# A change to a kernel

A Trainium2 kernel in Tile. Each change is traced through the code before it is run; then its result is given, and at the end why.

## The inputs

From the reference program:

~~~python
D_MODEL = 1024
BATCH = 1
SEQ = 512
DEPTH = 2
GRID_W = 64
CTX_LEN = 256
N_EVEN = (DEPTH + 1) // 2
N_ODD = DEPTH // 2
MLA_HEADS = 8
MLA_Q_RANK = 384
MLA_KV_RANK = 256
MLA_NOPE = 64
MLA_ROPE = 32
MLA_V = 64
MLA_QK = MLA_NOPE + MLA_ROPE
GQA_HEADS = 8
GQA_KV_HEADS = 2
GQA_DIM = 64
EVEN_SPLITS = (MLA_Q_RANK, MLA_KV_RANK, MLA_ROPE, GQA_HEADS * GQA_DIM,
               GQA_KV_HEADS * GQA_DIM, GQA_KV_HEADS * GQA_DIM)
EVEN_IN = sum(EVEN_SPLITS)
EVEN_MIX = MLA_HEADS * MLA_V + GQA_HEADS * GQA_DIM
MLSTM_HEADS = 8
MLSTM_QK = 64
MLSTM_V = 128
MLSTM_CONV = 3
MLSTM_CHUNK = 64
ODD_SPLITS = (2 * MLSTM_HEADS * MLSTM_QK, MLSTM_HEADS * MLSTM_V, MLSTM_HEADS * MLSTM_V, 4 * MLSTM_HEADS)
ODD_IN = sum(ODD_SPLITS)
D_FF = 2816
FFN_CONV = 3
Q_BLOCK = 128
ROPE_THETA = 10000.0
EPS = 1e-6
CHUNK = 64
N_A_LAYERS = DEPTH // 2
N_B_LAYERS = DEPTH - N_A_LAYERS
D_RNN = D_MODEL
N_LRU_BLOCKS = 8
LRU_BLOCK = D_RNN // N_LRU_BLOCKS
CONV_WIDTH = 4
LRU_C = 8.0
N_HEADS = 8
def setup_inputs(seed=0):
    out = dict(first_inputs(seed))
    for name, value in second_inputs(seed + 1).items():
        if name != "x":
            out[name + "_2"] = value
    return out
def setup_inputs(seed=0):
    import zlib
    import numpy as np
    out = dict(_drawn_inputs(seed))
    spreads = {}
    factors = {'norm1_g': 3.262,
     'ffn_conv_b': 7.068,
     'mla_qa_g': 8.0,
     'mla_kva_g': 7.062,
     'mla_q_g': 8.0,
     'mla_k_g': 8.0,
     'gqa_q_g': 8.0,
     'gqa_k_g': 8.0,
     'ml_conv_b': 7.579,
     'ml_out_g': 2.991,
     'ffn1_norm_2': 4.966,
     'ffn2_norm_2': 5.804,
     'mix_norm_2': 3.497,
     'rec_b_a_2': 8.0,
     'rec_b_x_2': 8.0,
     'kv_norm_2': 4.44,
     'k_norm_2': 8.0,
     'q_norm_2': 8.0,
     'lambda_q1_2': 6.787,
     'lambda_q2_2': 12.041,
     'sub_norm_2': 131.707}
    for name, (base, spread) in spreads.items():
        noise = np.random.default_rng([zlib.crc32(name.encode()), seed]).standard_normal(out[name].shape)
        drawn = base * np.exp(spread * noise) if base else spread * noise
        out[name] = __import__('jax').numpy.asarray(drawn.astype(out[name].dtype))
    for name, factor in factors.items():
        out[name] = (out[name] * factor).astype(out[name].dtype)
    return out
~~~

## The kernel

This version passes the check below. Parts that the changes do not touch are left out, as marked.

~~~python
import math
from contextlib import ExitStack
import numpy as np
import concourse.bacc as _bacc
import concourse.bass as bass
import concourse.tile as tile
from concourse import mybir
from concourse.bass_utils import run_bass_kernel_spmd
from concourse.masks import make_identity
F32 = mybir.dt.float32
F32R = mybir.dt.float32r
AF = mybir.ActivationFunctionType
# ... lines 13 to 16 left out
P = 128
D = 1024
NK = 8
T = 512
TC = 256
TT = T + TC
# ... lines 23 to 37 left out
def colblock(w, c0, n=P):
    return w[:, c0:c0 + n].rearrange("(k p) n -> p k n", p=P)
class Stream:
# ... lines 41 to 43 left out
        self.st, self.hl = {}, {}
    def add(self, key, ap, raw=False):
        self.req.append((key, ap, raw))
# ... lines 47 to 49 left out
        t = self.pool.tile([P, 1024], F32, tag="ws", bufs=self.nst, name=f"ws{j}")
        v = t[:, :a * b].rearrange("p (a b) -> p a b", b=b)
        self.nc.sync.dma_start(v, ap)
        self.st[j] = (t, a, b)
# ... lines 54 to 74 left out
    def advance(self, i, held):
        last = min(i - held + self.nhl - (1 if held else 2), len(self.req) - 1)
# ... lines 77 to 81 left out
    def get(self, key, held=0, lazy=False):
        i = self.i
        assert self.req[i][0] == key, (self.req[i][0], key)
        self.i += 1
        if lazy:
            assert i < self.ns
        else:
            self.advance(i, held)
        return self.hl.pop(i)
class Kernel:
    def __init__(self, tc, I, es):
        self.tc, self.nc, self.I, self.es = tc, tc.nc, I, es
        nc = self.nc
        self.cp = es.enter_context(tc.tile_pool(name="cp", bufs=1))
# ... lines 96 to 102 left out
        self.dp = es.enter_context(tc.tile_pool(name="dp", bufs=1, space=DRAM))
        self.ws = Stream(nc, self.wp, 3, 4)
        self.ada_plan, self.ada_run = [], []
# ... lines 106 to 108 left out
    def pool(self, name, side=None):
        s = ExitStack()
        p = s.enter_context(self.tc.tile_pool(name=name, bufs=1, side=side))
        return s, p
    def psum(self, **bufs):
        if self.psx is not None:
            self.psx.close()
        self.psx = ExitStack()
        self.ps = self.psx.enter_context(self.tc.tile_pool(name=self.nm("ps"), bufs=1, space=PSUM))
        self.pbufs = bufs or dict(E=1, M=2)
    def bank(self, tag):
        p, n = (self.ps2, 2) if tag == "D" else (self.ps, self.pbufs[tag])
        return p.tile([P, 2, 512] if tag in "DET" else [P, 512], F32, tag=tag, bufs=n, name=self.nm(tag))
    def dbl(self):
        self.nd += 1
        return self.bank("E" if "E" in self.pbufs and self.nd % 3 == 0 else "D")
    def mps(self):
# ... lines 126 to 131 stand in the diff
        make_identity(nc, self.ident)
        self.ones = cp.tile([P, P], F32, name="ones")
        nc.vector.memset(self.ones, 1.0)
        self.mhalf = cp.tile([P, 32], F32, name="mhalf")
        nc.vector.memset(self.mhalf, -0.5)
    def vectors(self):
# ... lines 138 to 141 left out
        row = P
        o = 0
        for name, n in VECS:
# ... lines 145 to 150 left out
            done = 0
            while done < n:
                if row == P:
# ... lines 154 to 158 left out
                    row = 0
# ... lines 160 to 169 left out
    def vcols(self, first):
        nc = self.nc
        for t, c0, n in self.vgroups[:1] if first else self.vgroups[1:]:
            q = self.mps()
            nc.tensor.transpose(q[:, :n], t[:n, :], self.ident[:n, :n])
            nc.vector.tensor_copy(self.VC[:, c0:c0 + n], q[:, :n])
    def v(self, name, i, n=1):
        o = self.vo[name] + i
        return self.VC[:, o:o + n]
# ... lines 179 to 185 left out
    def split(self, hi, lo, src, eng="v", scale=None):
        nc = self.nc
        if scale is None:
            nc.scalar.activation(hi, src, AF.Copy)
            (nc.vector if eng == "v" else nc.gpsimd).tensor_tensor(lo, src, hi, ALU.subtract)
        else:
            nc.scalar.activation(hi, src, AF.Copy, scale=scale)
            nc.vector.scalar_tensor_tensor(lo, src, scale, hi.bitcast(F32), ALU.mult, ALU.subtract)
    def fm(self, outs, w, x, nk=NK, k0=0, kw=0, first=True, last=True):
# ... lines 195 to 222 left out
    def rcols(self, acc, nt, eps=EPS, dim=D, tag="M"):
# ... lines 224 to 250 left out
    def deferred(self, gname, g0, eps=EPS):
# ... lines 252 to 255 left out
        d.acc = self.p512.tile([P, T], F32, tag="acc", bufs=1, name=self.nm("acc"))
# ... lines 257 to 284 left out
    def down512(self, key, gi, hs, scale, on_x=None):
# ... lines 286 to 304 left out
    def swiglu(self, key, d, on_x):
# ... lines 306 to 308 left out
        for gi, (m0, nm) in enumerate(GROUPS):
            for m in range(m0, m0 + nm):
# ... lines 311 to 313 left out
                if d.rB is None:
                    self.stat1(d)
                w = self.ws.get((key, "u", m))
                self.fm([(q[:, 1], sl)], w, d.x)
                if d.rB is None:
# ... lines 319 to 324 left out
                hs[m] = self.htiles()
                self.split(hs[m][0], hs[m][1], b)
# ... lines 327 to 339 stand in the diff
                a, z = k == 0, (j == nreq - 1 and kk == kc - 1)
                for t, o in zip(tiles, outs):
                    s = slice(t * P, (t + 1) * P)
                    nc.tensor.matmul(o, xh[:, off + k, s], wh[:, kk], start=a, stop=False)
                    nc.tensor.matmul(o, xh[:, off + k, s], wl[:, kk], start=False, stop=False)
                    nc.tensor.matmul(o, xl[:, off + k, s], wh[:, kk], start=False, stop=z)
            self.ada(ada)
    def plan_nat(self, key, w, c0, n, kc, hooks={}, ada=0):
        nk = w.shape[0] // P
        for j in range(nk // kc):
            if j in hooks:
                hooks[j]()
            self.ws.add((key, j), w[j * kc * P:(j + 1) * kc * P, c0:c0 + n].rearrange("(k p) n -> p k n", p=P))
            self.plan_ada(ada)
    def rec_consts(self):
# ... lines 355 to 357 left out
        y, w, s, s2, acc, e = t
# ... lines 359 to 377 left out
        I, ws = self.I, self.ws
# ... lines 379 to 406 left out
    def wout_end(self, key, x, evac, last=None):
# ... lines 408 to 416 left out
    def rec(self, d, on_x):
# ... lines 418 to 420 left out
        R = rp.tile([P, NK, T], F32, name="R")
        X = rp.tile([P, NK, T], F32, name="X")
# ... lines 423 to 425 left out
        A = p5.tile([P, NK, T], F32, tag="al", bufs=2, name="A")
# ... lines 427 to 472 left out
        after = {4: (0,), 5: (1,), 6: (2,),7:(3,),8:(4,),9:(5,), 10: (6, 7)}
# ... lines 474 to 567 left out
        I = self.I
# ... lines 569 to 575 left out
    def kv(self, d):
        nc, I = self.nc, self.I
        es, kp = self.pool("kp", "right")
        self.Kd = self.dp.tile([T, 16, 2, 64], F32, name="Kd")
# ... lines 580 to 582 left out
        raw, late = {}, []
# ... lines 584 to 603 left out
        hooks = {}
        for key in (("wk", 0), ("wk", 1), ("wv", 0), ("wv", 1)):
# ... lines 606 to 618 left out
            if key[0] == "wk":
                hooks = {t: lambda h=h, t=t: key_step(h, t) for t in range(4)}
            elif h == 0:
                late[-1][0]()
                hooks = {i: f[1] for i, f in enumerate(late)}
        es.close()
    def lam_consts(self):
        nc, cp, I = self.nc, self.cp, self.I
# ... lines 627 to 644 left out
        I = self.I
# ... lines 646 to 648 left out
    def diff(self, d, on_x):
        nc, I = self.nc, self.I
# ... lines 651 to 653 left out
        sc = ap.tile([P, 4, 16], F32, name="qsc")
# ... lines 655 to 660 left out
        kn, V, O = {}, {}, {}
        def load_v(h):
            V[h] = ap.tile([P, 4, P], F32, tag="dv", bufs=2, name=self.nm("dv"))
# ... lines 664 to 675 left out
        st = [dict() for h in range(8)]
# ... lines 677 to 698 left out
        units = [(h, i) for h in range(8) for i in range(4)]
        U = [dict(W=(i + 1) * P) for h, i in units]
        def S_(u):
# ... lines 702 to 709 left out
        def X(u):
# ... lines 711 to 722 left out
        def R(u):
# ... lines 724 to 729 left out
        def Tr(u):
# ... lines 731 to 734 left out
        def Cp(u):
# ... lines 736 to 738 left out
        def PV(u):
# ... lines 740 to 746 left out
        def Ev(u):
            h, i = units[u]
            if i == 0:
                O[h] = ap.tile([P, 4, P], F32, tag="do", bufs=2, name=self.nm("do"))
            nc.scalar.activation(O[h][:, i], U[u].pop("o"), AF.Copy, scale=U[u].pop("r")[:, 0:1])
        def piece(h, p, b):
# ... lines 753 to 761 left out
        def preT(u):
# ... lines 763 to 767 left out
        def preH(u):
            for src, hi, lo in U[u].get("pre", ()):
                nc.scalar.activation(hi, src, AF.Copy)
        def preL(u):
# ... lines 772 to 785 left out
        def n4(h):
            st[h]["f"] = b = self.bank("B")
            for t in range(4):
                nc.tensor.transpose(b[:, t * P:(t + 1) * P], O[h][:, t], self.ident)
        def n5h(h):
            nc.scalar.activation(hl[0][:, h], st[h]["f"], AF.Copy, scale=g)
        def n5l(h):
            nc.vector.scalar_tensor_tensor(hl[1][:, h], st[h].pop("f"), g, hl[0][:, h].bitcast(F32), ALU.mult,
                                           ALU.subtract)
        def last(f):
            return lambda u: f(units[u][0]) if units[u][1] == 3 else None
        def first(p):
            for src, hi, lo in piece(0, p, self.mps()):
                nc.scalar.activation(hi, src, AF.Copy)
# ... lines 800 to 806 stand in the diff
                nc.vector.scalar_tensor_tensor(r2, d.r[:, :4], 1.0 / 64, d.r[:, :4], ALU.mult, ALU.mult)
                nc.vector.tensor_scalar(r8, d.r[:, :4], 0.125, None, ALU.mult)
            for t in range(4):
# ... lines 810 to 813 left out
                else:
                    nc.scalar.activation(q, src, AF.Copy)
# ... lines 816 to 822 left out
        self.psum(A=1, B=2, V=1)
        preT(-1)
        S_(0)
        preH(-1)
        preL(-1)
        def bg(u):
            if u < 8:
# ... lines 830 to 838 stand in the diff
            nc.vector.tensor_tensor(self.xT[:, n], q, self.xT[:, n], ALU.add)
            on_x(n)
# ... lines 841 to 843 left out
    def ada_consts(self):
# ... lines 845 to 848 left out
        self.S4 = cp.tile([P, 8, 4], F32R, name="S4")
        self.split(self.S4[:, :, 0:2], self.S4[:, :, 2:4], self.S2)
        self.fold = cp.tile([4, 2], F32, name="fold")
        nc.vector.tensor_tensor(self.fold, self.ident[0:4, 0:2], self.ident[0:4, 2:4], ALU.add)
# ... lines 853 to 902 stand in the diff
        return self.A[layer][:, i, who:who + 1]
    def scale_cols(self, layer, piece, gname, name):
        t = self.cp.tile([P, 8, 2], F32, name=name)
        g = self.v(gname, layer * 8, 8).unsqueeze(2).to_broadcast([P, 8, 2])
        self.nc.vector.scalar_tensor_tensor(t, self.A[layer][:, piece * 8:piece * 8 + 8], 1.0, g, ALU.add, ALU.mult)
        return t
    def parts(self, ctx):
        r = [(0, slice(0, T), lambda n: self.xT[:, n])]
        if ctx:
            r.append((1, slice(T, TT), lambda n: self.cT[:, n]))
        return r
    def halves(self, ctx):
        if ctx:
            return self.parts(True)
# ... lines 917 to 920 left out
    def mod_sq(self, part, n):
        nc = self.nc
        who, s, x = part
        acc = self.acc[:, s]
# ... lines 925 to 932 left out
        for p, part in enumerate(self.halves(ctx)):
# ... lines 934 to 936 left out
                q = (self.mps() if p and i < 2 else self.bank("D")[:, 0])[:, :w]
# ... lines 938 to 947 left out
    def plan_cffn(self, layer, ada=()):
        self.ada_jobs(*ada)
        I = self.I
# ... lines 951 to 965 left out
    def cffn(self, layer, x, ctx, on_x, z, znext):
# ... lines 967 to 970 left out
        key = ("cf", layer)
        for gi, (m0, nm) in enumerate(GROUPS):
            for m in range(m0, m0 + nm):
                q = self.dbl()
                if ctx:
                    c = [self.mps()] if m else [self.mps(), self.bank("A")]
                    c = [c[i % len(c)][:, i * TC:(i + 1) * TC] for i in range(2)]
                jobs = []
                for i, kk in enumerate(("cg", "cu")):
                    outs = [(q[:, i], lat)]
                    if ctx:
                        outs.append((c[i], cs))
                    elif m == 0:
                        outs = [(q[:, i, h[1]], h[1]) for h in self.halves(False)]
# ... lines 985 to 1006 left out
    def cdown(self, layer, gi, hs, ctx, on_x, znext):
# ... lines 1008 to 1010 left out
        key = ("cf", layer)
# ... lines 1012 to 1017 left out
        split = gi == 3 and znext is not None
        parts = self.parts(ctx)
        for n in range(NK - NLAST if split else NK):
            w = self.ws.get((key, "d", gi, n))
            q = self.dbl()
            outs = [(q[:, i, :s.stop - s.start], s) for i, (who, s, x) in enumerate(parts)]
            mm(w, outs)
            for p, (o, _) in zip(parts, outs):
                self.add_to(p, n, o, layer, 5)
                if gi == 3:
                    on_x(p, n)
        if split:
            w = [self.ws.get((key, "d", gi, NK - NLAST + i), i) for i in range(NLAST)]
            self.last_ones(ctx, lambda i, s, q: mm(w[i], [(q, s)]), lambda p, n, q: self.add_to(p, n, q, layer, 5),
                           znext, on_x)
    def x_tile(self, t):
# ... lines 1034 to 1041 stand in the diff
        r = pool.tile([P, 6], F32, name="xr")
        q = {}
        def sq(t):
            h = raw[:, t].rearrange("p (u n) -> p u n", u=2)
# ... lines 1046 to 1048 left out
            m = self.tmp(2, tag="mb", bufs=3)
            nc.vector.tensor_tensor(m[:, 0:1], ss[:, t, 0:1], ss[:, t, 1:2], ALU.add)
            nc.vector.tensor_scalar(m[:, 0:1], m[:, 0:1], 1.0 / D, EPS, ALU.mult, ALU.add)
            nc.gpsimd.tensor_tensor(r[:, t:t + 1], m[:, 0:1], self.mhalf[:, 0:1], ALU.pow)
        def tr(t):
            nc.vector.tensor_scalar(raw[:, t], raw[:, t], r[:, t:t + 1], None, ALU.mult)
            q[t] = self.dbl().rearrange("p a b -> p (a b)")
            for n in range(NK):
                nc.tensor.transpose(q[t][:, n * P:(n + 1) * P], raw[:, t, n * P:(n + 1) * P], self.ident)
        def cp(t):
            if t % 2:
                nc.vector.tensor_copy(raw[:, t], q.pop(t))
            else:
# ... lines 1062 to 1104 stand in the diff
            for lag, f in stages:
                if 0 <= u - lag < n:
                    f(u - lag)
            if tail is not None and u >= n:
                tail(u - n)
    @staticmethod
    def finals(units, fin):
        last = len(set(t for _, t in units)) - 1
        def once(f):
            def g(u):
                if units[u][1] == last:
                    f(units[u][0])
            return g
        return tuple((5 + i, once(f)) for i, f in enumerate(fin))
# ... lines 1119 to 1125 stand in the diff
        kr6 = pC.tile([P, 6, 32], F32, name="kr6")
        esO, pO = self.pool("attO", "right")
        O = pO.tile([P, 6, D], F32, name="attO")
        esG, pG = self.pool("attG", "right")
        G = pG.tile([P, 6, 512], F32, name="rawG")
        G2 = pG.tile([P, 6, 256], F32, name="rawG2")
        scG = pG.tile([P, 6, 8], F32, name="scG")
        M2 = pG.tile([P, 6, 256], F32, name="rawM2")
        esD, pD = self.pool("attD", "right")
        Kd = pD.tile([P, 6, 2, 2, 64], F32, name="gkd")
        esM, pM = self.pool("attM", "right")
        M = pM.tile([P, 6, 384], F32, name="rawM")
        es7, p7 = self.pool("p7", "left")
        x = (p7.tile([P, NK, TT], F32R, name="x7h"), p7.tile([P, NK, TT], F32R, name="x7l"))
        for t in range(6):
            nc.sync.dma_start(O[:, t], self.x_tile(t))
        self.consts()
        self.vcols(True)
        self.ada_consts()
        self.start(x, O, pM)
# ... lines 1146 to 1149 left out
        g_gq = self.bcast(I["gqa_q_g"][0], 64, "ggq", pD)
        g_gk = self.bcast(I["gqa_k_g"][0], 64, "ggk", pD)
        tq = self.rope_loads(pD, "rope64_c", "rope64_s", 64, 4, "tq")
# ... lines 1153 to 1158 stand in the diff
            self.headms(q, 8, 64, ss[:, :8])
# ... lines 1160 to 1166 stand in the diff
                a = self.tmp(512, tag="tb").rearrange("p (h n) -> p h n", n=64)
                self.rope(a, qv, tq[0][:, t], tq[1][:, t], 2, "ta", out2=qv)
                a = self.tmp(512, tag="tb")[:, 0:128].rearrange("p (h n) -> p h n", n=64)
                self.rope(a, kv, tk[0][:, t], tk[1][:, t], 2, "ta", out2=kv)
# ... lines 1171 to 1178 stand in the diff
            self.rope_gain(tk, g_gk, 2)
            self.rope_gain(tmq, g_mq[:, 64:96], 2)
            self.rope_gain(tmk, g_mk[:, 64:96], 2)
        ss = pC.tile([P, 6, 2], F32, name="lss")
        r = pC.tile([P, 6, 2], F32, name="lr")
        LM, LN = (M, M2), (384, 256)
        def lstat(t, i):
            s = self.tmp(512, tag="sq")
            nc.scalar.activation(s[:, :LN[i]], LM[i][:, t], AF.Square, accum_out=ss[:, t, i:i + 1])
        def lnorm(i):
            self.powm(r[:, :, i], ss[:, :, i], 1.0 / LN[i], EPS, 6)
            for t in range(6):
# ... lines 1191 to 1202 stand in the diff
                        nc.vector.tensor_copy(dst[:, t, d0:d0 + m], o[t][:, c0:c0 + m])
                    else:
                        nc.scalar.activation(dst[:, t, d0:d0 + m], o[t][:, c0:c0 + m], AF.Copy)
                if g == 2:
                    lstat(t, 0)
            if g == 2:
                lnorm(0)
        es7.close()
        esL, pL = self.pool("attL", "left")
        lh = pL.tile([P, 5, TT], F32R, name="lath")
        ll = pL.tile([P, 5, TT], F32R, name="latl")
        esg, pg = self.pool("attg", "left")
        kh = pg.tile([P, 2, TT], F32R, name="gkh")
        kl = pg.tile([P, 2, TT], F32R, name="gkl")
        for c in range(3):
            b = self.dbl().rearrange("p a b -> p (a b)")
# ... lines 1219 to 1237 stand in the diff
            if h % 2 or i == 1:
                return []
# ... lines 1240 to 1245 left out
            for t in range(t0, t1):
                nc.tensor.transpose(b[:, (t - t0) * P:(t - t0 + 1) * P], G[:, t, h // 2 * P:(h // 2 + 1) * P], self.ident)
            r = []
            for c in range(2):
                o = slice(t0 * P, t1 * P)
                r.append((b[c * 64:c * 64 + 64, :(t1 - t0) * P],
# ... lines 1252 to 1263 left out
        def scores_g(h, t, b, c0, c1):
# ... lines 1265 to 1267 left out
        def prep_m(h, i, b):
# ... lines 1269 to 1271 left out
            if i < 2:
                for t in range(4):
                    nc.tensor.transpose(b[0:96, t * P:(t + 1) * P], (Q, K)[i][:, t, h], self.ident)
                return [(b[0:96], [z[0:96, i, 0:T] for z in qk])]
            for j in range(4):
                nc.tensor.transpose(b[0:96, j * P:(j + 1) * P], (Q, K)[j // 2][:, 4 + j % 2, h], self.ident)
            return [(b[0:96].rearrange("p (i q) -> p i q", i=2), [z[0:96, :, T:] for z in qk])]
        def scores_m(h, t, b, c0, c1):
            (qh, kh_), (ql, kl_) = ((z[:, 0], z[:, 1]) for z in st[8 + h]["qk"])
            ts_ = slice(t * P, (t + 1) * P)
            o = b[:, c0:c1]
# ... lines 1283 to 1289 stand in the diff
            U = [dict(W=768 if t < 4 else 256) for h, t in units]
            def S(u):
                h, t = units[u]
                d = U[u]
                d["s"] = b = self.bank("D").rearrange("p a b -> p (a b)")
                if t == 4 and h < 7:
                    U[u - 1]["pre"] = prep(h + 1, 2, b[:, 0:512])
                if d["W"] == 768:
                    scores(h, t, b, 0, 512)
                scores(h, t, b, 512, 768)
            def X(u):
                h, t = units[u]
# ... lines 1302 to 1310 left out
            def R(u):
                z = U[u]["z"]
                nc.vector.reciprocal(z[:, 0:1], z[:, 0:1])
            def Tr(u):
# ... lines 1315 to 1331 left out
            def PV(u):
                h, t = units[u]
                d = U[u]
                d["o"] = q = self.bank("V")[:, 0:64]
                p = d.pop("p")
                j0 = 6 - d["W"] // P
                for j in range(j0, 6):
                    nc.tensor.matmul(q, p[:, j * P:(j + 1) * P], value(h, j), start=j == j0, stop=j == 5)
            def Ev(u):
                h, t = units[u]
                d = U[u]
                nc.vector.tensor_scalar(O[:, t, c0 + h * 64:c0 + h * 64 + 64], d.pop("o"), d.pop("z")[:, 0:1], None,
                                        ALU.mult)
            def preT(u):
# ... lines 1346 to 1356 stand in the diff
                        nc.vector.tensor_tensor(dst[1], src, dst[0], ALU.subtract)
            for i in range(3):
                U[0]["pre"] = prep(0, i, self.bank("AAV"[i]))
# ... lines 1360 to 1370 stand in the diff
        Q = pN.tile([P, 6, 8, 96], F32, name="mq")
        K = pN.tile([P, 6, 8, 96], F32, name="mk")
        V = pN.tile([P, 6, 8, 64], F32, name="mv")
        w = [self.ws.get(("aq", k), k) for k in range(3)]
        late = None
        for t in range(6):
            b = self.dbl()
            bf = b.rearrange("p a b -> p (a b)")
            s = slice(t * P, (t + 1) * P)
            for k in range(3):
                wh, wl = w[k][0][:, 0], w[k][1][:, 0]
                for c0, c1 in ((0, 512), (512, 768)):
                    o = bf[:, c0:c1]
                    nc.tensor.matmul(o, lh[:, k, s], wh[:, c0:c1], start=k == 0, stop=False)
# ... lines 1385 to 1404 left out
        for t in range(6):
# ... lines 1406 to 1427 left out
            kp = self.tmp(32, tag="kp").unsqueeze(1)
            krv = kr.unsqueeze(1)
            if t < 4:
                self.rope(kp, krv, tmk[0][:, t], tmk[1][:, t], 2, "kp2")
            else:
                nc.vector.tensor_tensor(kp, krv, g_mk[:, 64:96].unsqueeze(1), ALU.mult)
            if late is not None:
                late()
            def late(t=t, r8=r8, kp=kp, bv=bv):
                nc.vector.tensor_tensor(K[:, t, :, 0:64], bv[:, :, 0], r8.unsqueeze(2).to_broadcast([P, 8, 64]),
                                        ALU.mult)
                nc.gpsimd.tensor_tensor(K[:, t, :, 64:96], kp.to_broadcast([P, 8, 32]),
# ... lines 1440 to 1494 stand in the diff
        w = I["ml_w_in"][0]
        for c in (4, 5, 6, 7, 0, 1, 2, 3):
# ... lines 1497 to 1499 left out
        for h in range(2):
            self.plan_nat(("mv", h), w, 1024 + h * 512, 512, 2, ada=2)
# ... lines 1502 to 1504 left out
    def ml_gates(self, x, pg):
        nc, I = self.nc, self.I
        R = 40
        st = []
# ... lines 1509 to 1524 left out
        f, i, e, F, U = (pg.tile([R, TT], F32, name=f"mg{k}") for k in "fieFU")
# ... lines 1526 to 1529 left out
        nc.scalar.activation(e, e, AF.Exp, scale=-1.0)
# ... lines 1531 to 1571 left out
    def ml_in(self, x, es7, z, openx):
        nc, I = self.nc, self.I
# ... lines 1574 to 1581 left out
        def job(c, lazy=False):
            q = self.dbl()
            outs = [(q[:, 0], lat)] + ([(q[:, 1, :TC], cs)] if c >= 4 else [])
# ... lines 1585 to 1596 left out
        first = [job(4, True), job(5, True)]
        self.fm_side(first, x, z.late)
        self.esc.close()
        self.acc = self.px.tile([P, T], F32, name="accm")
# ... lines 1601 to 1603 left out
        for c in (6, 7, 0, 1, 2, 3):
            outs, w = job(c)
# ... lines 1606 to 1626 left out
    def ml_heads(self, x, esi, pi, es7, openx):
        nc = self.nc
        esp, pp = self.pool("mlp", "left")
        st = [dict() for h in range(8)]
        units = [(h, j) for h in range(8) for j in range(4)]
        U = [dict(c=TC + P * j, Wf=TC + P * (j + 1), Wb=P * (4 - j) + TC) for h, j in units]
        def til(shape, tag, bufs, dt=F32, pool=None):
# ... lines 1634 to 1673 left out
        def S_(u):
# ... lines 1675 to 1692 left out
        def M(u):
# ... lines 1694 to 1706 left out
        def R(u):
# ... lines 1708 to 1713 left out
        def Tr(u):
# ... lines 1715 to 1723 left out
        def PV(u):
# ... lines 1725 to 1740 left out
        def n3(h):
            O = st[h]["O"]
            nc.vector.tensor_tensor(O, O, st[h].pop("r")[:, :4].unsqueeze(2).to_broadcast([P, 4, P]), ALU.mult)
        def n4(h):
            st[h]["f"] = b = self.bank("B")
            O = st[h].pop("O")
# ... lines 1747 to 1757 left out
        def last(f):
            return at(3, f)
# ... lines 1760 to 1775 left out
        self.psum(T=1, V=1, B=1)
# ... lines 1777 to 1790 left out
        self.psum(M=2, A=2)
        part = self.parts(False)[0]
# ... lines 1793 to 1803 left out
    def main(self, out):
        nc, tc, es, I = self.nc, self.tc, self.es, self.I
        f1, f2 = "ffn1_w_%s_2", "ffn2_w_%s_2"
        def plan_sw(key, f, layer):
            self.plan_swiglu(key, I[f % "gate"][layer], I[f % "up"][layer], I[f % "down"][layer])
        self.plan_start()
        self.plan_attn()
        self.plan_cffn(0, ada=((0, 5), (1, 1), (1, 0), (1, 2), (1, 4)))
        self.plan_mlstm(ada=(3, 5))
# ... lines 1813 to 1816 left out
        self.plan_kv()
        plan_sw("c", f1, 1)
# ... lines 1819 to 1839 stand in the diff
        esh.close()
        z1.run(x7)
        def open5():
            self.p512 = es.enter_context(tc.tile_pool(name="p512", bufs=1))
# ... lines 1844 to 1851 left out
        self.psum()
# ... lines 1853 to 1860 left out
        d5.acc = d4.acc
# ... lines 1862 to 1883 left out
    def mod_norm(self, layer, psc, psh, gname, ctx):
# ... lines 1885 to 1887 left out
        z.r, z.q, ts = {}, {}, {}
# ... lines 1889 to 1929 left out
        def run(x):
            z.x = x
            chunks(0, x, (0, 1))
            stats(1)
            chunks(0, x, (2, 3))
            diag(1)
            chunks(0, x, (4, 5, 6, 7))
# ... lines 1937 to 1940 left out
        z.stats, z.bcast, z.run, z.late = stats, bcast, run, late
# ... lines 1942 to 1947 left out
def axial(n_tokens, rot):
    rows = n_tokens // 64
    row = np.repeat(np.arange(rows), 64).astype(np.float32)
# ... lines 1951 to 1977 left out
    data = {n: np.ascontiguousarray(inputs[n]) for n in _DATA}
# ... lines 1979 to 1987 left out
~~~

## The check

Each version is built for the chip and then run in the instruction-level simulator with its race detector on. The run must end, and the outputs must be finite and agree with the reference within bounds. A version can fail by a data race, a semaphore race, a deadlock, NaN or inf, wrong values, a read of memory that it has not written, or a refusal by the build. The simulator fills memory that was never written with NaN and refuses most reads of bytes that still belong to an earlier tile. Tile gives a tile its slot at its first write; tiles of one tag take their slots in the order in which the code first writes them, while other ready work may be reordered; a deadlock over slots is found when the kernel is built.

## Change 1, to the kernel above

~~~diff
--- before.py
+++ after.py
@@ -126,6 +126,8 @@
         return self.bank("M")
     def tmp(self, n, dt=F32, tag=None, bufs=2):
         return self.tp.tile([P, n], dt, tag=tag or f"t{n}", bufs=bufs, name=self.nm("t"))
+    def warm(self, func):
+        self.nc.scalar.activation(self.tmp(2, tag="mb", bufs=3), self.ones[:, 0:2], func)
     def consts(self):
         nc, cp = self.nc, self.cp
         self.ident = cp.tile([P, P], F32, name="ident")
@@ -327,13 +329,15 @@
                 if m == m0 and gi:
                     self.down512(key, gi - 1, hs, 0.5)
         self.down512(key, 3, hs, 0.5, on_x)
-    def nat(self, key, nreq, x, tiles, outs, off=0, hooks={}, ada=0):
+    def nat(self, key, nreq, x, tiles, outs, off=0, hooks={}, extra={}, ada=0):
         nc = self.nc
         xh, xl = x
         for j in range(nreq):
             if j in hooks:
                 hooks[j]()
             wh, wl = self.ws.get((key, j))
+            if j in extra:
+                extra[j]()
             kc = wh.shape[1]
             for kk in range(kc):
                 k = j * kc + kk
@@ -800,7 +804,7 @@
                 nc.vector.tensor_tensor(lo, src, hi, ALU.subtract)
         for h in range(2):
             o = self.four()
-            hooks = {1: lambda: first(1), 2: lambda: first(2), 3: lambda: first(0)} if h else {}
+            hooks = {1: lambda: first(1), 2: lambda: first(2), 3: lambda: (first(0), self.warm(AF.Exp))} if h else {}
             self.nat(("wq", h), 4, d.x, range(4), o, hooks=hooks)
             if h == 0:
                 self.stat1(d)
@@ -830,9 +834,9 @@
                 (qnorm if u % 2 else qsq)(1, u // 2)
             if u == 8:
                 late[0]()
-        self.pipeline(len(units), ((3, Cp), (1, preH), (8, last(n5h)), (0, X), (1, R), (1, preL), (8, last(n5l)),
+        self.pipeline(len(units), ((3, Cp), (1, preH), (9, last(n5h)), (0, X), (1, R), (1, preL), (9, last(n5l)),
                                    (5, Ev), (5, last(n1)), (6, last(n2)), (7, last(n3)), (0, bg),
-                                   (-1, S_), (0, preT), (7, last(n4)), (2, Tr), (4, PV)),
+                                   (-1, S_), (0, preT), (8, last(n4)), (2, Tr), (4, PV)),
                       lambda i: self.wout_k("wo", hl, i) if i < NK - 1 else None)
         self.psum()
         def evac(n, q):
@@ -853,50 +857,50 @@
         self.A = [cp.tile([P, 48, 2], F32, name=f"ada{i}") for i in range(2)]
         self.pending = []
     def ada_jobs(self, *pieces):
-        for p in pieces:
-            for h in p[2:] or (0, 1):
-                for j in range(4):
-                    self.ada_plan.append((p[0], p[1], h, j))
-                    self.ada_run.append((p[0], p[1], h, j))
+        for layer, piece, *part in pieces:
+            for c0, n in (part,) if part else ((0, 4), (4, 4)):
+                for j in range(n):
+                    self.ada_plan.append((layer, piece, c0, n, j))
+                    self.ada_run.append((layer, piece, c0, n, j))
     def plan_ada(self, n):
         for i in range(min(n, len(self.ada_plan))):
-            layer, piece, h, j = self.ada_plan.pop(0)
-            c0 = piece * D + h * 512
-            w = self.I["ada_w"][layer]
-            self.ws.add(("ada", layer, piece, h, j),
-                        w[j * 2 * P:(j + 1) * 2 * P, c0:c0 + 512].rearrange("(k p) n -> p k n", p=P))
+            job = self.ada_plan.pop(0)
+            layer, piece, c0, n, j = job
+            k = 8 // n
+            o = piece * D + c0 * P
+            self.ws.add(("ada",) + job, self.I["ada_w"][layer][j * k * P:(j + 1) * k * P, o:o + n * P]
+                        .rearrange("(k p) n -> p k n", p=P))
     def ada(self, n, flush=True):
         nc = self.nc
         for i in range(n):
             if not self.ada_run or self.ws.req[self.ws.i][0] != ("ada",) + self.ada_run[0]:
                 return
-            layer, piece, h, j = self.ada_run.pop(0)
+            layer, piece, c0, n, j = job = self.ada_run.pop(0)
             if j == 1:
                 self.ada_flush()
             if j == 0:
                 self.ada_q = self.bank("A" if "A" in self.pbufs else "M")
-            q = self.ada_q
-            w = self.ws.get(("ada", layer, piece, h, j))
-            for kk in range(2):
-                k = 2 * j + kk
-                nc.tensor.matmul(q[0:4], self.S4[:, k], w[0][:, kk], start=k == 0, stop=False)
-                nc.tensor.matmul(q[0:4], self.S4[:, k], w[1][:, kk], start=False, stop=k == 7)
-            if j == 3:
+            q = self.ada_q[0:4, :n * P]
+            w = self.ws.get(("ada",) + job)
+            for kk in range(8 // n):
+                k = 8 // n * j + kk
+                nc.tensor.matmul(q, self.S4[:, k], w[0][:, kk], start=k == 0, stop=False)
+                nc.tensor.matmul(q, self.S4[:, k], w[1][:, kk], start=False, stop=k == 7)
+            if j == n - 1:
                 row = self.tmp(512, tag="arow", bufs=1)
-                nc.scalar.activation(row[0:4], q[0:4], AF.Copy)
-                self.pending.append((layer, piece, h, row))
+                nc.scalar.activation(row[0:4, :n * P], q, AF.Copy)
+                self.pending.append((layer, piece * 8 + c0, n, row))
                 if flush:
                     self.ada_flush()
     def ada_flush(self):
         nc = self.nc
-        for layer, piece, h, row in self.pending:
+        for layer, i, n, row in self.pending:
             q = self.bank("A" if "A" in self.pbufs else "M")
-            for j in range(4):
+            for j in range(n):
                 nc.tensor.matmul(q[:, 2 * j:2 * j + 2], row[0:4, j * P:(j + 1) * P], self.fold, start=True, stop=True)
-            i = piece * 8 + h * 4
-            b = self.v("ada_b", layer * 48 + i, 4)
-            nc.vector.tensor_tensor(self.A[layer][:, i:i + 4], q[:, 0:8].rearrange("p (j u) -> p j u", u=2),
-                                    b.unsqueeze(2).to_broadcast([P, 4, 2]), ALU.add)
+            b = self.v("ada_b", layer * 48 + i, n)
+            nc.vector.tensor_tensor(self.A[layer][:, i:i + n], q[:, 0:2 * n].rearrange("p (j u) -> p j u", u=2),
+                                    b.unsqueeze(2).to_broadcast([P, n, 2]), ALU.add)
         self.pending = []
     def mod(self, layer, piece, n, who):
         i = piece * 8 + n
@@ -1034,8 +1038,8 @@
         I = self.I
         return I["x"][0, t * P:(t + 1) * P, :] if t < 4 else I["ctx"][0, (t - 4) * P:(t - 3) * P, :]
     def plan_start(self):
-        self.ada_jobs((0, 1, 0), (0, 0, 0), (0, 1, 1), (0, 0, 1), (0, 2), (0, 4), (0, 3))
-        self.plan_ada(8)
+        self.ada_jobs(*((0, p, c0, 2) for c0 in (0, 2, 4, 6) for p in (1, 0)), (0, 2), (0, 4), (0, 3))
+        self.plan_ada(6)
     def start(self, x, raw, pool):
         nc = self.nc
         ss = pool.tile([P, 6, 2], F32, name="xss")
@@ -1062,43 +1066,49 @@
                 nc.scalar.activation(raw[:, t], q.pop(t), AF.Copy)
         self.pipeline(6, ((0, sq), (1, tr), (2, cp)))
         self.a10 = pool.tile([P, 8, 2], F32, name="a10")
-        self.start_half(x, raw, 0)
-    def start_half(self, x, raw, h):
-        nc = self.nc
-        self.ada(8, False)
+        self.start_part(x, raw, 0)
+    def start_part(self, x, raw, c0):
+        nc = self.nc
+        self.ada(2 if c0 else 4, False)
         self.ada_flush()
-        s = slice(4 * h, 4 * h + 4)
-        g = self.v("norm1_g", 4 * h, 4).unsqueeze(2).to_broadcast([P, 4, 2])
-        nc.vector.scalar_tensor_tensor(self.a10[:, s], self.A[0][:, 8 + 4 * h:12 + 4 * h], 1.0, g, ALU.add, ALU.mult)
+        s = slice(c0, c0 + 2)
+        g = self.v("norm1_g", c0, 2).unsqueeze(2).to_broadcast([P, 2, 2])
+        nc.vector.scalar_tensor_tensor(self.a10[:, s], self.A[0][:, 8 + c0:10 + c0], 1.0, g, ALU.add, ALU.mult)
         ts = {}
-        def affine(i):
-            n = 4 * h + i
-            ts[i] = self.tmp(TT, tag="ca", bufs=3)
-            out = ts[i].rearrange("p (t s) -> p t s", s=P)
+        def affine(n):
+            ts[n] = self.tmp(TT, tag="ca", bufs=3)
+            out = ts[n].rearrange("p (t s) -> p t s", s=P)
             for who, c in ((0, slice(0, 4)), (1, slice(4, 6))):
                 nc.vector.tensor_scalar(out[:, c], raw[:, c, n * P:(n + 1) * P], self.a10[:, n, who:who + 1],
                                         self.mod(0, 0, n, who), ALU.mult, ALU.add)
-        def parts(i):
-            self.split(x[0][:, 4 * h + i], x[1][:, 4 * h + i], ts.pop(i))
-        self.pipeline(4, ((0, affine), (1, parts)))
+        for n in (c0, c0 + 1):
+            affine(n)
+        for n in (c0, c0 + 1):
+            self.split(x[0][:, n], x[1][:, n], ts.pop(n))
+        if c0 < 6:
+            self.ada(2, False)
     def plan_attn(self):
         I = self.I
         w = I["att_w_in"][0]
         for g, (c0, n) in enumerate(((672, 384), (1056, 384), (0, 384), (384, 288))):
-            self.plan_nat(("ai", g), w, c0, n, 2, hooks={} if g else {2: lambda: self.plan_ada(8)},
-                          ada=(0, 2, 2, 0)[g])
-        self.plan_ada(8)
+            self.plan_nat(("ai", g), w, c0, n, 2, hooks={} if g else {j: lambda n=n: self.plan_ada(n) for j, n in ((1, 4), (2, 4), (3, 2))},
+                          ada=(0, 1, 1, 1)[g])
         wq, wk = I["mla_w_qb"][0], I["mla_w_kvb"][0]
         for k in range(3):
             self.ws.add(("aq", k), wq[k * P:(k + 1) * P].unsqueeze(1))
         for k in range(2):
             self.ws.add(("ak", k), wk[k * P:(k + 1) * P].unsqueeze(1))
         wo = I["att_w_out"][0]
+        def x1(tiles):
+            for t in tiles:
+                self.ws.add(("x1", t), self.x_tile(t).unsqueeze(1), raw=True)
+        x1(range(4))
         for n in range(NK):
             self.ws.add(("ao", n), colblock(wo, n * P))
+            if n < 6:
+                self.plan_ada(2)
             if n == 0:
-                for t in range(6):
-                    self.ws.add(("x1", t), self.x_tile(t).unsqueeze(1), raw=True)
+                x1(range(4, 6))
     @staticmethod
     def pipeline(n, stages, tail=None):
         for u in range(n + max(l for l, _ in stages)):
@@ -1119,7 +1129,7 @@
     def six(self):
         ds = [self.dbl() for _ in range(3)]
         return [d[:, i] for d in ds for i in range(2)]
-    def attn(self):
+    def attn(self, openx):
         nc, I = self.nc, self.I
         esC, pC = self.pool("attC", "right")
         scM = pC.tile([P, 6, 8], F32, name="scM")
@@ -1153,6 +1163,7 @@
         tk = self.rope_loads(pD, "rope64_c", "rope64_s", 64, 4, "tk")
         tmq = self.rope_loads(pC, "rope32_c", "rope32_s", 32, 4, "tmq")
         tmk = self.rope_loads(pC, "rope32_c", "rope32_s", 32, 4, "tmk")
+        gscales = []
         def gnorm(t):
             q, k = G[:, t], G2[:, t, 0:128]
             ss = self.tmp(16, tag="ss16")
@@ -1160,7 +1171,6 @@
             self.headms(k, 2, 64, ss[:, 8:10])
             r = self.tmp(16, tag="rh16")
             self.powm(r[:, :10], ss[:, :10], 1.0 / 64, EPS, 10)
-            nc.vector.tensor_scalar(scG[:, t], r[:, :8], 0.125, None, ALU.mult)
             qv, kv = q.rearrange("p (h n) -> p h n", n=64), k.rearrange("p (h n) -> p h n", n=64)
             rk = r[:, 8:10].unsqueeze(2).to_broadcast([P, 2, 64])
             if t < 4:
@@ -1171,8 +1181,16 @@
             else:
                 nc.vector.tensor_tensor(qv, qv, g_gq.unsqueeze(1).to_broadcast([P, 8, 64]), ALU.mult)
                 nc.vector.tensor_tensor(kv, kv, g_gk.unsqueeze(1).to_broadcast([P, 2, 64]), ALU.mult)
-            for u in range(2):
-                (nc.vector if u else nc.gpsimd).tensor_tensor(Kd[:, t, :, u], kv, rk, ALU.mult)
+            def scales():
+                nc.vector.tensor_scalar(scG[:, t], r[:, :8], 0.125, None, ALU.mult)
+                for u in range(2):
+                    (nc.vector if u else nc.gpsimd).tensor_tensor(Kd[:, t, :, u], kv, rk, ALU.mult)
+            gscales.append(scales)
+        def gstep(t):
+            if gscales:
+                gscales.pop()()
+            if t < 6:
+                gnorm(t)
         def tables():
             nc.vector.tensor_tensor(g_mq[:, 0:64], g_mq[:, 0:64], g_mk[:, 0:64], ALU.mult)
             self.rope_gain(tq, g_gq, 2)
@@ -1191,12 +1209,14 @@
                 nc.gpsimd.tensor_scalar(LM[i][:, t], LM[i][:, t], r[:, t, i:i + 1], 1.0, ALU.mult, ALU.mult)
         cuts = (((G, 0, 0, 384),), ((G, 384, 0, 128), (G2, 0, 128, 256)),
                 ((M, 0, 0, 384),), ((M2, 0, 0, 256), (kr6, 0, 256, 32)))
-        hooks = ({2: lambda: self.start_half(x, O, 1)}, {0: lambda: (self.vcols(False), tables())},
-                 {j: lambda t=j: gnorm(t) for j in range(4)}, {0: lambda: gnorm(4), 1: lambda: gnorm(5)})
+        hooks = ({j: lambda j=j: self.start_part(x, O, 2 * j) for j in (1, 2, 3)}, {})
+        extra = ({}, {0: lambda: (self.vcols(False), tables())}, {j: lambda t=j: gstep(t) for j in range(4)},
+                 {j: lambda t=j + 4: gstep(t) for j in range(3)})
         for g, cut in enumerate(cuts):
             n = sum(c[3] for c in cut)
             o = self.six()
-            self.nat(("ai", g), 4, x, range(6), [b[:, :n] for b in o], hooks=hooks[g], ada=(0, 2, 2, 0)[g])
+            self.nat(("ai", g), 4, x, range(6), [b[:, :n] for b in o], hooks=hooks[g > 0], extra=extra[g],
+                     ada=(0, 1, 1, 1)[g])
             for t in range(6):
                 for dst, d0, c0, m in cut:
                     if t % 2:
@@ -1219,19 +1239,18 @@
             for t in range(6):
                 nc.tensor.transpose(b[:, t * P:(t + 1) * P], M[:, t, c * P:(c + 1) * P], self.ident)
             self.split(lh[:, c], ll[:, c], b[:, :TT], scale=self.v("mla_qa_g", c))
-            self.ada(2)
         esM.close()
         for c in range(2):
             b = self.dbl().rearrange("p a b -> p (a b)")
             for t in range(6):
                 nc.tensor.transpose(b[:, t * P:(t + 1) * P], Kd[:, t, c].rearrange("p u n -> p (u n)"), self.ident)
             self.split(kh[:, c], kl[:, c], b[:, :TT])
-            self.ada(2)
         esD.close()
-        for t in range(6):
-            lstat(t, 1)
-        lnorm(1)
         st = {}
+        def kv_norm():
+            for t in range(6):
+                lstat(t, 1)
+            lnorm(1)
         def prep_g(h, i, b):
             if (i == 1 and 2 <= h < 4) or (i == 2 and h == 3):
                 return lat_kv(h, i, b)
@@ -1283,7 +1302,7 @@
             nc.tensor.matmul(o, qh[0:96, ts_], kh_[0:96, c0:c1], start=True, stop=False)
             nc.tensor.matmul(o, qh[0:96, ts_], kl_[0:96, c0:c1], start=False, stop=False)
             nc.tensor.matmul(o, ql[0:96, ts_], kh_[0:96, c0:c1], start=False, stop=True)
-        def run(prep, scores, value, sc, c0):
+        def run(prep, scores, value, sc, c0, then=None, more=None):
             self.psum(A=2, B=1, V=1)
             esW, pW = self.pool(self.nm("attW"), "left")
             units = [(h, t) for h in range(8) for t in range(6)]
@@ -1346,11 +1365,15 @@
                 h, t = units[u]
                 if t < 2 and h < 7:
                     U[u]["pre"] = prep(h + 1, t, self.bank("A"))
+                elif more is not None and 2 <= t < 4 and 2 <= h < 6:
+                    U[u]["pre"] = U[u].get("pre", []) + more(h - 2, t - 2, self.bank("A"))
             def preH(u):
                 for src, dst, *g in U[u].get("pre", ()):
                     nc.scalar.activation(dst[0], src, AF.Copy, scale=g[0] if g else 1.0)
             def preL(u):
                 for src, dst, *g in U[u].pop("pre", ()):
+                    if len(dst) == 1:
+                        continue
                     if g:
                         nc.vector.scalar_tensor_tensor(dst[1], src, g[0], dst[0].bitcast(F32), ALU.mult, ALU.subtract)
                     else:
@@ -1360,11 +1383,14 @@
                 preH(0)
                 preL(0)
             S(0)
+            if then is not None:
+                then()
             self.pipeline(len(units), ((2, CpB), (1, preH), (0, X), (1, R), (2, CpA), (4, Ev), (1, preL),
                                        (-1, S), (0, preT), (1, Tr), (3, PV)))
             esW.close()
             self.psum()
-        run(prep_g, scores_g, lambda h, j: G2[:, j, 128 + h // 4 * 64:192 + h // 4 * 64], scG, 512)
+        run(prep_g, scores_g, lambda h, j: G2[:, j, 128 + h // 4 * 64:192 + h // 4 * 64], scG, 512,
+            kv_norm)
         esg.close()
         esG.close()
         esN, pN = self.pool("attN", "right")
@@ -1440,55 +1466,69 @@
                                         r8.unsqueeze(2).to_broadcast([P, 8, 32]), ALU.mult)
         late()
         esL.close()
+        openx()
         esm, pm = self.pool("attm", "right")
-        run(prep_m, scores_m, lambda h, j: V[:, j, h], scM, 0)
+        def x1(t, i, b):
+            if i == 0:
+                st["x1"] = self.ws.get(("x1", t))[:, 0]
+            for n in range(4):
+                c = (4 * i + n) * P
+                nc.tensor.transpose(b[:, n * P:(n + 1) * P], st["x1"][:, c:c + P], self.ident)
+            return [(b.rearrange("p (n s) -> p n s", s=P), (self.xT[:, 4 * i:4 * i + 4, t * P:(t + 1) * P],))]
+        run(prep_m, scores_m, lambda h, j: V[:, j, h], scM, 0, more=x1)
         esm.close()
         esN.close()
         self.O = O
         return esO, esC
-    def attn_out(self, esO, openx, z, done):
-        nc = self.nc
-        openx()
+    def attn_out(self, esO, z, done):
+        nc = self.nc
+        self.esc, pc = self.pool("pc", "left")
+        self.cT = pc.tile([P, NK, TC], F32, name="cT")
+        self.acc = pc.tile([P, TT], F32, name="accm")
         eh, ph = self.pool("aoh", "left")
         xh = ph.tile([P, NK, TT], F32R, name="aoxh")
         xl = ph.tile([P, NK, TT], F32R, name="aoxl")
+        w0 = self.ws.get(("ao", 0))
+        self.ada(2, False)
         for t in range(6):
             b = self.dbl().rearrange("p a b -> p (a b)")
             for n in range(NK):
                 nc.tensor.transpose(b[:, n * P:(n + 1) * P], self.O[:, t, n * P:(n + 1) * P], self.ident)
+            if t > 3:
+                self.load_x1(t)
             o = slice(t * P, (t + 1) * P)
             self.split(xh[:, :, o], xl[:, :, o], b.rearrange("p (n q) -> p n q", q=P))
         for e in esO:
             e.close()
+        self.psum(M=2, A=2)
         parts = self.parts(True)
         for n in range(NK - NLAST):
-            w = self.ws.get(("ao", n))
+            w = self.ws.get(("ao", n)) if n else w0
             q = self.bank("D")
             outs = ((q[:, 0], slice(0, T)), (q[:, 1, :TC], slice(T, TT)))
             self.fm(outs, w, (xh, xl))
-            if n == 0:
-                self.load_x1()
+            if n:
+                self.ada(2, False)
             for p, (o, _) in zip(parts, outs):
                 self.add_to(p, n, o, 0, 2)
                 self.mod_sq(p, n)
+        self.ada_flush()
         w = [self.ws.get(("ao", NK - NLAST + i), i) for i in range(NLAST)]
         self.last_ones(True, lambda i, s, q: self.fm([(q, s)], w[i], (xh, xl)),
                        lambda p, n, q: self.add_to(p, n, q, 0, 2), z, self.mod_sq)
         done()
         eh.close()
-    def load_x1(self):
-        nc = self.nc
-        for t in range(6):
-            w = self.ws.get(("x1", t))[:, 0]
-            q = self.dbl().rearrange("p a b -> p (a b)")
-            for n in range(NK):
-                nc.tensor.transpose(q[:, n * P:(n + 1) * P], w[:, n * P:(n + 1) * P], self.ident)
-            o = self.xT[:, :, t * P:(t + 1) * P] if t < 4 else self.cT[:, :, (t - 4) * P:(t - 3) * P]
-            qv = q.rearrange("p (n s) -> p n s", s=P)
-            if t % 2:
-                nc.vector.tensor_copy(o, qv)
-            else:
-                nc.scalar.activation(o, qv, AF.Copy)
+    def load_x1(self, t):
+        nc = self.nc
+        w = self.ws.get(("x1", t), 1)[:, 0]
+        q = self.dbl().rearrange("p a b -> p (a b)")
+        for n in range(NK):
+            nc.tensor.transpose(q[:, n * P:(n + 1) * P], w[:, n * P:(n + 1) * P], self.ident)
+        o, qv = self.cT[:, :, (t - 4) * P:(t - 3) * P], q.rearrange("p (n s) -> p n s", s=P)
+        if t % 2:
+            nc.vector.tensor_copy(o, qv)
+        else:
+            nc.scalar.activation(o, qv, AF.Copy)
     def plan_mlstm(self, ada=()):
         I, ws = self.I, self.ws
         self.ada_jobs(*((1, p) for p in ada))
@@ -1819,21 +1859,17 @@
         self.plan_diff()
         plan_sw("d", f2, 1)
         self.vectors()
-        esO = self.attn()
         def openx():
             self.px = es.enter_context(tc.tile_pool(name="px", bufs=1))
             self.xT = self.px.tile([P, NK, T], F32, name="xT")
-            self.esc, pc = self.pool("pc", "left")
-            self.cT = pc.tile([P, NK, TC], F32, name="cT")
-            self.acc = pc.tile([P, TT], F32, name="accm")
+        esO = self.attn(openx)
         z = self.mod_norm(0, 4, 3, "norm2_g", True)
         x7 = []
         def done():
             es7, p7 = self.pool("p7b", "right")
             x7[:] = p7.tile([P, NK, TT], F32R, name="x7h"), p7.tile([P, NK, TT], F32R, name="x7l"), es7
             z.run(x7)
-        self.psum(M=2, A=2)
-        self.attn_out(esO, openx, z, done)
+        self.attn_out(esO, z, done)
         esh, self.hp = self.pool("hp0", "right")
         z1 = self.mod_norm(1, 1, 0, "norm1_g", True)
         self.cffn(0, x7[:2], True, self.mod_sq, z, z1)
~~~

### Trace

1. The diff in order.
- `warm`: a two-column ACT write into tag `mb`.
- `nat`: `extra`, called after `ws.get`.
- `diff`: `warm(AF.Exp)` added; `n4` at lag 8 and `n5h`/`n5l` at lag 9.
- `ada_*`: jobs become (layer, piece, c0, n, j).
- `plan_start`, `start_part`: four parts of two chunks.
- `plan_attn`: request order; `x1` split into 0–3 and 4–5.
- `attn`: `gscales`/`gstep`, the `ada(2)` calls removed, `kv_norm` moved into `run`, `more=x1`, `openx` earlier.
- `attn_out`: `pc` opened, `w0` held, `ada(2, False)` per chunk, `psum(M=2, A=2)` moved inside.
- `main`: `px` split from `pc`.

2. Job shapes. n=2 gives k=4 and a request [P,4,256]; n=4 gives [P,2,512]. Both hold 1024 elements, matching the `ws` tile. For n=2, j=1 covers chunks 4..7, so `start=k == 0` and `stop=k == 7` each occur once per group. `q[:, 0:2 * n]` reshapes to [P,n,2]. Closed.

3. Does the opening request order match the gets? The queue starts with six jobs, then `ai0` 0, four jobs, `ai0` 1, four, `ai0` 2, two, `ai0` 3. At run time `start_part(0)` takes 4+2. The hooks at j=1, 2, 3 run before each get and take 2+2, 2+2 and 2, the last because `if c0 < 6` is false. The total is 16. Trip j uses chunks 2j and 2j+1, exactly those that `start_part(2 * j)` has just split. Closed.

4. `arow` has one buffer. In the n=2 form j=1 is also the last j. `ada_flush()` precedes the new `row`, so the pending row is read before its successor is written. The open `ada_q` and the flush bank are the two M banks; each `ada_q` is copied out before a third is needed. `ada_b` is read at columns 0..15 before `vcols(False)`, the same columns that the two old halves covered. Closed.

5. Later requests. Groups 1–3 plan and run one job after each of four gets: (0,2,0,4), (0,2,4,4), (0,4,0,4). Twelve jobs remain: (0,4,4,4) and both parts of (0,3). The plan continues `aq`, `ak`, `x1` 0–3, `ao0`, two jobs, `x1` 4–5, `ao1`, two jobs, up to `ao5`, two jobs. `attn_out` gets `ao0`, two jobs, `x1` 4 and 5, then `ao1` and two jobs per trip. This matches for NLAST = 2; its value is left out. Both parts of piece 2 are flushed before `add_to(..., 0, 2)`.

6. Can the held `w0` starve the stream? `get` of the first job has last = i+2: `ao0`, two jobs and a raw `x1`, so three split slots of four. `x1` 4 with held 1 reaches `ao1`; `x1` 5 reaches the next job. Live splits are then `ao0`, `ao1` and one job, the earlier jobs having been consumed. The three staging slots carry `x1` 4, `x1` 5 and `ao1`; the next load needs `x1` 4 released, and its transposes are written before the get of `x1` 5. The staging loop itself is left out. No cycle appears.

7. `gstep`. At t it runs the scales of t-1, then `gnorm(t)`; t=6 only drains. `r` has two buffers and `scales` closes over its own `r`, `kv` and `t`. Group 3 trips 0..2 cover 4, 5 and 6, so all six `Kd` rows and `scG` columns are written before the transposes. `kv_norm` is written after `S(0)`; `lat_kv` first occurs for h=2, i=1, prepared at unit 7. `M2` lives in `pG`, closed after `run`. Closed.

8. `more`. Heads 2..5 with t=2, 3 give x1 tiles 0..3 and i = 0, 1. At step t=3, S for t=4 runs first in the stage list and sets `U[u - 1]["pre"]`; `preT` then appends through `.get("pre", [])`, losing nothing. Bank A is [P,512]; `preH` evacuates it by ACT one step later into [P,4,128], and `preL` skips one-element destinations. i covers chunks 0..3 and 4..7 and t covers 512 columns, so `xT` is whole. `st["x1"]` survives exactly until the next unit. `cT` gets tiles 4 and 5 from `load_x1`, after `pc` opens.

9. `diff` lags. O[h] is first written at step 4h+5, and `n4` reads it at 4h+11; O[h+2] starts at 4h+13, so two `do` buffers suffice. hl[:, 6] is written at step 36, and `wout_k` for 6 runs at step 38. hl[:, 7] is written at step 40, before the remaining wout work. The extra tail trips i=7, 8 are excluded by `i < NK - 1`. `warm` reads `ones`, set in `consts`.

10. `ada_q` across the pool change. In `attn_out`, the first `ada(2, False)` runs j=0 and j=1 of (0,4,4,4) into an M bank, since `pbufs` is then E, M. After the six transposes `self.psum(M=2, A=2)` closes that pool. At n=1 the next `ada(2, False)` writes j=2 and j=3 into the same `self.ada_q` and copies it to `row`. So a tile is written and read after its pool has closed, with an accumulation group open. Is it overwritten? By the Trainium skill's PSUM page a `first_mm` write or an engine write in that bank × quadrant could disturb it. Between the switch and the copy, the printed lines for n=0 and n=1 take only `self.bank("D")` from `ps2`; the first new A bank comes at n=2, j=0, after the copy. The middle of `mod_sq` and the body of `add_to` are left out.

11. Does the release order hold? A tile's release depends on all of its accessors, so the late matmuls and the row copy count, and the A bank of n=2 waits for them. None of those accessors depends on a new-pool tile, so no cycle follows. Whether the builder rejects a use after close is unseen; this is the weakest point.

12. Space. `px` adds at least the 16 KiB of `xT` during the second `run`, when `attL` (30 KiB) is already gone. `attW` and other pools are left out, so no total can be formed. The left stack order is px, then attW (closed), then pc, aoh, which is properly nested.

13. Weighing. Request order, bank counts and tile lifetimes close on the printed lines. The riskiest access is the `ada_q` group spanning `self.psum(M=2, A=2)`; no new-pool bank is taken before its copy `nc.scalar.activation(row[0:4, :n * P], q, AF.Copy)`. Second is space under the earlier `px`. The forecast is a pass, with real doubt at that pool boundary.

Verdict before the run: it passes the check (chance of passing: 57 in 100).

### Result

The version passed the check.

## Why change 1 passed

A near version read memory that it had not written, or went out of bounds:

~~~text
RuntimeError: Attempt to read data for sbuf tensor mqh_797_4102 (id: 687) accessed memory that's potentially conflicting with
  - mqh_690_3723 (line 1289, 
~~~

From that version to this one:

~~~diff
--- before.py
+++ after.py
@@ -1367,5 +1367,5 @@
                     U[u]["pre"] = prep(h + 1, t, self.bank("A"))
                 elif more is not None and 2 <= t < 4 and 2 <= h < 6:
-                    U[u]["pre"] = more(h - 2, t - 2, self.bank("A"))
+                    U[u]["pre"] = U[u].get("pre", []) + more(h - 2, t - 2, self.bank("A"))
             def preH(u):
                 for src, dst, *g in U[u].get("pre", ()):
~~~

The easiest break is in `preT`, which gives the new `more` work the same `"pre"` key that `S` already uses. At the step of the unit with t=3, `(-1, S)` runs for t=4 and executes `U[u - 1]["pre"] = prep(h + 1, 2, b[:, 0:512])`. `(0, preT)` comes later in the stage list. For h from 2 to 5 it then reaches the `more` branch for that same unit.

The line that holds is `U[u].get("pre", []) + more(h - 2, t - 2, self.bank("A"))`: it appends, so `preH` and `preL` still evacuate the transposes to `z[0:96, :, T:]`.

The near version assigned `more(...)` alone. That dropped the third part for heads 3 to 6, so columns T onward of their query/key tiles were never written. `scores_m` reads those columns, and the message reports exactly such a read: `mqh_797_4102` conflicting with the earlier `mqh_690_3723`. Which head it was is not printed; head 3, the first affected, is likely.

The rule, from the code and the check: a list that one producer has already filled and that `preH`/`preL` drain later must be extended by the next producer, and most reads of bytes left over from an earlier tile are refused.

On a chip. No chip run of this version is shown, and a pass in the simulator leaves that open.

The trace in hindsight. The forecast was right. Step 8 decided it: it saw `S` fill the unit's `"pre"` before `preT` and the `.get("pre", [])` keep it, which is the near version's fault exactly. The recounts agree: 6+4+4+2 = 16 opening jobs, 12 remaining jobs, n4 at 4h+11 against 4h+13, hl[:, 6] at step 36, and `xT` at 16 KiB.

Step 13 ranked the `ada_q` group across `self.psum(M=2, A=2)` above step 8's line. The pass settles that doubt for the build and simulator, along with the space doubt of step 12. Steps 5, 6, 10, 11 and 12 leaned on left-out parts: NLAST, the staging loop, `mod_sq` and `add_to`, the builder's pool close, and the other pools.

To carry over. When a change adds a second producer to a per-unit work list in a software pipeline, run the stage order for the unit where both producers fire and check that the later one appends rather than assigns.
